# A change to a kernel

A Trainium2 kernel in raw Bass. Each change is traced through the code before it is run; then its result is given, and at the end why.

## The inputs

From the reference program:

~~~python
D_MODEL = 1024
BATCH = 1
SEQ = 512
DEPTH = 1
MIX_WIDTH = D_MODEL
ATT_WIDTH = MIX_WIDTH // 2
RWKV_WIDTH = MIX_WIDTH - ATT_WIDTH
HD_ATT = 64
H_ATT = ATT_WIDTH // HD_ATT
HD_RWKV = 64
H_RWKV = RWKV_WIDTH // HD_RWKV
Q_LORA = 256
KV_LATENT = 128
IDX_HEADS = 8
IDX_DIM = 64
TOPK_MAX = 256
Q_BLOCK = 128
NUM_BUCKETS = 32
MAX_DISTANCE = 128
DECAY_LORA = 64
AAA_LORA = 64
GATE_LORA = 160
GN_EPS = 64e-5
ATT_COLS = Q_LORA + KV_LATENT + IDX_DIM + IDX_HEADS
RWKV_COLS = 3 * RWKV_WIDTH + DECAY_LORA + AAA_LORA + GATE_LORA
IN_COLS = ATT_COLS + RWKV_COLS
D_FF = -(-8 * D_MODEL // 768) * 256
NORM_EPS = 1e-6
DEPTH_2 = 2
CHUNK = 64
RMS_EPS = 1e-6
D_FF_2 = 2816
POOL_WINDOWS = (2, 4, 8, 16)
POOL_GROUP = D_MODEL // 8
POOL_WIDTH = POOL_GROUP * len(POOL_WINDOWS)
FOX_HEADS = 8
FOX_HEAD_DIM = D_MODEL // (2 * FOX_HEADS)
FOX_WIDTH = FOX_HEADS * FOX_HEAD_DIM
AB_IN = POOL_WIDTH + 3 * FOX_WIDTH + FOX_HEADS
AB_MIX = POOL_WIDTH + FOX_WIDTH
MLA_HEADS = 16
MLA_V = 64
def setup_inputs(seed=0):
    out = dict(first_inputs(seed))
    for name, value in second_inputs(seed + 1).items():
        if name != "x":
            out[name + "_2"] = value
    return out
def setup_inputs(seed=0):
    import zlib
    import numpy as np
    out = dict(_drawn_inputs(seed))
    spreads = {}
    factors = {'mix_post_norm': 2.98,
     'ffn_post_norm': 3.696,
     'q_norm': 4.289,
     'kv_norm': 4.446,
     'idx_k_norm': 4.831,
     'w_decay_up': 8.0,
     'a0': 3.581,
     'k_k': 8.0,
     'k_a': 3.007,
     'ln_x_gain': 4.314,
     'ln_x_bias': 8.0,
     'mla_q_norm_2': 8.0,
     'mla_kv_norm_2': 8.0}
    for name, (base, spread) in spreads.items():
        noise = np.random.default_rng([zlib.crc32(name.encode()), seed]).standard_normal(out[name].shape)
        drawn = base * np.exp(spread * noise) if base else spread * noise
        out[name] = __import__('jax').numpy.asarray(drawn.astype(out[name].dtype))
    for name, factor in factors.items():
        out[name] = (out[name] * factor).astype(out[name].dtype)
    return out
~~~

## The kernel

This version passes the check below. Parts that the changes do not touch are left out, as marked.

~~~python
import math
from collections import namedtuple
from contextlib import ExitStack
import numpy as np
import concourse.bass as bass
from concourse import mybir
F32 = mybir.dt.float32
F32R = mybir.dt.float32r
I32 = mybir.dt.int32
ALU = mybir.AluOpType
ACT = mybir.ActivationFunctionType
AX = mybir.AxisListType
P = 128
T = 512
D = 1024
KD = D // P
# ... lines 17 to 19 left out
TB = T // P
C = 64
# ... lines 22 to 28 left out
RING = 4
WC = 256
SLOT = KD * WC
# ... lines 32 to 47 left out
    at, out = base, {}
# ... lines 49 to 63 left out
    def __init__(self):
        self.segments, self.order, self.n, self.mark, self.splits = {}, [], 0, 0, 0
    def add(self, name, count, src, marks=2, split=True):
        s = {"name": name, "n0": self.n, "count": count, "src": src, "marks": marks, "mark0": self.mark,
             "split": split, "split0": self.splits}
        self.segments[name] = s
        self.order.append(s)
        self.n += count
        self.mark += marks * count
        self.splits += count * split
# ... lines 74 to 78 left out
    def tile(self, name, c, k):
        s = self.segments[name]
        return s["mark0"] + k + 1 + s["marks"] * c
# ... lines 82 to 84 left out
class Core:
    def __init__(self, nc, ctx, io, plan):
        self.nc, self.ctx, self.io, self.plan = nc, ctx, io, plan
        sb = lambda name, shape, dt=F32: ctx.enter_context(nc.sbuf_tensor(name, shape, dt))
# ... lines 89 to 92 left out
        self.coef = sb("coef", [P, 64])
# ... lines 94 to 97 left out
        self.ring = sb("ring", [P, RING, SLOT])
        self.fh = self.fl = self.fx = None
        self.rs = sb("rs", [P, T])
        self.bank = [ctx.enter_context(nc.psum_tensor(f"bank{i}", [P, 512], F32)) for i in range(8)]
        self.loaded = [sem(f"chunk_loaded{i}") for i in range(RING)]
        self.tiles_done, self.high_done, self.low_done = sem("tiles_done"), sem("high_done"), sem("low_done")
        self.dsa_bias_in, self.dsa_weights_in, self.dsa_values_in = sem("dsa_bias_in"), sem("dsa_weights_in"), sem("dsa_values_in")
# ... lines 105 to 111 stand in the diff
        a, b = CONST[name]
        return self.const[:, a:b]
# ... lines 114 to 128 left out
        dst = self.ring[:, n % RING, 0:a * b].rearrange("p (a b) -> p a b", a=a)
        sp.dma_start(dst, src).then_inc(self.loaded[n % RING], 16)
class SumOfSquares:
    def __init__(self, K, st, tag, src, dst, bank):
        self.K, self.src, self.dst, self.bank = K, src, dst, bank
        self.s_sq, self.s_add, self.s_sum = st.sems(f"{tag}_squared", f"{tag}_added", f"{tag}_summed")
    def square(self, k):
        self.K.nc.scalar.activation(self.dst[k], self.src[k], ACT.Square).then_inc(self.s_sq, 1)
    def add(self, e, ops):
        d = self.dst
        for k in range(1, len(d) - 1):
            e.wait_ge(self.s_sq, k + 1)
            last = ops.tensor_tensor(d[0], d[0], d[k], ALU.add)
            if k < len(d) - 2:
                e.drain()
        if len(d) > 2:
            last.then_inc(self.s_add, 1)
    def columns(self, pe):
        K, d = self.K, self.dst
# ... lines 148 to 155 left out
        K = self.K
        K.nc.scalar.activation(K.warm[:, :], K.k("eps")[:, 0:1], ACT.Sqrt)
class Rstd:
    def __init__(self, K, st, tag, bank, out, width, sums=None):
        self.K, self.bank, self.out, self.width, self.sums = K, bank, out, width, sums
        self.col = st.sb(f"{tag}_root", [P, TB])
        self.value = K.bank[out][:, :]
        self.s_root, self.s_inv, self.s_out = st.sems(f"{tag}_root", f"{tag}_inverse", f"{tag}_spread")
    def root(self, act):
        K = self.K
        if self.sums:
            act.wait_ge(self.sums.s_sum, 1)
        K.nc.scalar.activation(self.col[:, :], K.bank[self.bank][:, 0:TB], ACT.Sqrt, bias=K.k("eps")[:, 0:1],
                               scale=1.0 / self.width).then_inc(self.s_root, 1)
    def invert(self, dve):
        dve.wait_ge(self.s_root, 1)
        self.K.nc.vector.reciprocal(self.col[:, :], self.col[:, :]).then_inc(self.s_inv, 1)
    def spread(self, pe):
        K = self.K
        pe.wait_ge(self.s_inv, 1)
        for b in range(TB):
            last = pe.matmul(K.bank[self.out][:, b * P:(b + 1) * P], self.col[:, b:b + 1].broadcast_to([P, P]), K.k("ident"),
                             start=True, stop=True)
        last.then_inc(self.s_out, 1)
def tiles_of(x):
    return [x[:, k, :] for k in range(KD)]
class Ahead:
    DONE = KD - 2
    def __init__(self, K, st, gain, exact=False):
        self.K, self.gain, self.exact = K, gain, exact
        self.s_sq, self.s_hh, self.s_lo, self.s_acc = st.sems("next_squared", "next_high", "next_low", "next_squares_added")
    def scalar(self, k):
        K = self.K
# ... lines 189 to 193 left out
        K = self.K
# ... lines 195 to 198 left out
    def add(self, pool):
        K = self.K
        for k in range(1, self.DONE):
            pool.wait_ge(self.s_sq, k + 1)
            K.nc.gpsimd.tensor_tensor(K.h[:, 0, :], K.h[:, 0, :], K.h[:, k, :], ALU.add)
            if k < self.DONE - 1:
                pool.drain()
            else:
                pool.drain().then_inc(self.s_acc, 1)
# ... lines 208 to 234 stand in the diff
            last = pe.matmul(K.bank[5][:, b * P:(b + 1) * P], self.col[:, b:b + 1].broadcast_to([P, P]), K.k("ident"), start=True, stop=True)
        last.then_inc(self.s_spread, 1)
# ... lines 237 to 253 stand in the diff
        self.acc, self.sq, self.scaled, self.cross = room[0:3], room[3:5], room[5:7], room[7:9]
        self.s_h, self.s_sq, self.s_cross, self.s_acc, self.s_pair, self.s_own, self.s_sum, self.s_root = st.sems(
            "h", "squared", "crossed", "added", "pair", "own_sums", "sums", "root")
    def scalar(self, n, bank):
        K, act = self.K, self.K.nc.scalar
# ... lines 259 to 267 left out
        K = self.K
# ... lines 269 to 274 left out
        K, c = self.K, self.coef(KD - 1)
# ... lines 276 to 290 left out
        K, last, ones = self.K, (KD - 1) % 2, self.K.k("ones")[:, 0:1]
        col = lambda a, b: K.bank[6][:, a:b]
        part = lambda x, b: x[:, b * P:(b + 1) * P]
# ... lines 294 to 307 left out
    def root(self, act):
        K = self.K
        act.wait_ge(self.s_own, 1)
        K.nc.scalar.activation(K.post_inv, K.bank[6][:, 0:8:2], ACT.Sqrt, bias=K.k("eps")[:, 0:1], scale=1.0 / D).then_inc(self.s_root, 1)
    def inverse(self, dve):
        dve.wait_ge(self.s_root, 1)
        self.K.nc.vector.reciprocal(self.K.post_inv, self.K.post_inv)
class MixNorm:
    def __init__(self, K, st, coef, gain, shift):
        self.K, self.coef, self.gain, self.shift = K, coef, gain, shift
        self.s_u, self.s_root, self.s_inv, self.s_post, self.s_norm, self.s_h = st.sems(
            "new_squares", "root", "inverse", "post_spread", "norm_spread", "normed")
    def spread(self, pe):
        K = self.K
        for col, bank, s, first in ((K.post_inv, 5, self.s_post, None), (K.next_inv, 7, self.s_norm, self.s_inv)):
            if first:
                pe.wait_ge(first, 1)
            for b in range(TB):
                last = pe.matmul(K.bank[bank][:, b * P:(b + 1) * P], col[:, b:b + 1].broadcast_to([P, P]), K.k("ident"), start=True, stop=True)
            last.then_inc(s, 1)
    def new_squares(self, dve):
        K, v = self.K, self.K.nc.vector
# ... lines 330 to 339 left out
    def root(self, act):
        K = self.K
        act.wait_ge(self.s_u, 1)
        K.nc.scalar.activation(K.next_inv, K.next_inv, ACT.Sqrt, bias=K.k("eps")[:, 0:1], scale=1.0 / D).then_inc(self.s_root, 1)
    def inverse(self, dve):
        dve.wait_ge(self.s_root, 1)
        self.K.nc.vector.reciprocal(self.K.next_inv, self.K.next_inv).then_inc(self.s_inv, 1)
    def update(self, dve, k):
        K, v = self.K, self.K.nc.vector
# ... lines 349 to 357 left out
    def high(self, act, k, dst):
        act.wait_ge(self.s_h, k + 1)
        return self.K.nc.scalar.activation(dst, self.K.h[:, k, :], ACT.Identity, bias=self.shift(k))
# ... lines 361 to 368 stand in the diff
        self.mix = MixNorm(K, st, *mix) if mix else None
        self.pieces = K.plan.segments[first]["n0"] if (defer or source or mix) and not self.prev else None
        if defer or mix:
            self.hh, self.hl = K.fh, K.fl
        elif sec.act:
# ... lines 374 to 391 stand in the diff
    def high(self, act, name, r, words=SLOT):
        K, s = self.K, self.K.plan.segments[name]
# ... lines 394 to 404 left out
    def low(self, dve, name, r, words=SLOT):
        K, s = self.K, self.K.plan.segments[name]
# ... lines 407 to 418 left out
    def mix_scalar(self, act, name):
        K, c = self.K, self.nc.scalar.copy
# ... lines 421 to 430 left out
        for k in range(KD):
# ... lines 432 to 449 stand in the diff
            if k:
# ... lines 451 to 456 stand in the diff
        n = self.pieces
        act.wait_ge(K.loaded[n % RING], 16 * (n // RING + 1))
        if n >= 2:
            act.wait_ge(K.tiles_done, K.plan.used(n - 2))
        for at, k in enumerate(source.order):
# ... lines 462 to 482 stand in the diff
            pe.wait_ge(self.s_wl, at // 2 + 1)
        pe.wait_ge(self.s_hl, at + 1)
        return self.hh[:, k, :], self.hl[:, k, :]
    def chunk(self, pe, name, r, width):
        K, s = self.K, self.K.plan.segments[name]
# ... lines 488 to 491 left out
        return tuple(w[:, n % 2, 0:k * width].rearrange("p (k n) -> p k n", n=width) for w in (self.wh, self.wl))
# ... lines 493 to 519 stand in the diff
                act.wait_ge(self.post.s_x, k + 1)
                self.nc.scalar.mul(self.hh[:, k, :], K.x[:, k, :], self.defer(k)).then_inc(self.s_hh, 1)
# ... lines 522 to 529 left out
    def features_deferred(self, dve, name):
        K, v = self.K, self.nc.vector
        a, b = Ahead.DONE, KD - 1
        if self.post:
            self.post.inverse(dve)
# ... lines 535 to 545 stand in the diff
            v.scalar_tensor_tensor(self.hl[:, k, :], K.x[:, k, :], self.defer(k), self.hh[:, k, :].bitcast(F32),
                                   ALU.mult, ALU.subtract).then_inc(self.s_hl2 if k % 2 else self.s_hl, 1)
# ... lines 548 to 554 left out
        K = self.K
# ... lines 556 to 558 left out
        K = self.K
# ... lines 560 to 562 left out
    def deferred_inverse(self, dve):
        K = self.K
        if self.defer:
# ... lines 566 to 591 stand in the diff
            return self.features_deferred(dve, name)
    def features_pool(self, pool):
        K = self.K
        if self.post:
            for k in range(1, KD):
                pool.wait_ge(self.s_sq, k + 1)
                ins = self.nc.gpsimd.tensor_tensor(K.h[:, 0, :], K.h[:, 0, :], K.h[:, k, :], ALU.add)
# ... lines 599 to 609 stand in the diff
                pe.wait_ge(self.s_wl, k // 2 + 1)
            pe.wait_ge(self.s_hl, k + 1)
# ... lines 612 to 625 left out
    last, n = None, 0
# ... lines 627 to 634 left out
        last = pe.matmul(out, al, bh, start=False, stop=stop and cur is None)
# ... lines 636 to 650 left out
        for m, (wh, wl) in enumerate(weights):
# ... lines 652 to 657 left out
        last = pe.matmul(out, a, b, start=start and n == 0, stop=stop and n == len(pairs) - 1)
    return last
def stage(K, name):
    st = ExitStack()
# ... lines 662 to 671 left out
    st.sem = sem
    st.sb = lambda n, shape, dt=F32: st.enter_context(nc.sbuf_tensor(f"{name}_{n}", shape, dt))
    st.sems = lambda *ns: [sem(n) for n in ns]
    return st
class Section:
    def __init__(self, K, name, hidden=False):
        self.K, self.st, self.parts, self.act = K, stage(K, name), [], None
        self.wh, self.wl = self.st.sb("wt_hi", [P, 2, SLOT], F32R), self.st.sb("wt_lo", [P, 2, SLOT], F32R)
        if hidden:
            self.act = (self.st.sb("act_hi", [P, 8, T], F32R), self.st.sb("act_lo", [P, 8, T], F32R),
                        self.st.sb("silu", [P, 2, T]), self.st.sb("act", [P, 2, T]))
    def part(self, name):
        return self.st.enter_context(stage(self.K, name))
    def add(self, part):
        if self.parts:
            self.parts[-1].follow = part.first
        part.lead, part.follow = not self.parts, None
        self.parts.append(part)
# ... lines 690 to 714 left out
    dst = rows[at:at + cnt, which, :]
# ... lines 716 to 737 left out
    def __init__(self, K, st, name, first, at=0, count=None, rows=(6, 7), turned=5):
        self.K, self.nc, self.name, self.first = K, K.nc, name, first
        self.seg = K.plan.segments[name]
        self.at, self.count, self.rows, self.turned = at, count or self.seg["count"], rows, turned
        self.row = st.sb("row", [P, 2, WC])
        self.zero = st.sb("mod_zero", [P, WC])
        self.s_silu, self.s_row, self.s_turned, self.s_clear = st.sems("silu_c", "row_out", "row_turned", "mod_cleared")
    def begin(self, pe):
        K = self.K
        pe.wait_ge(self.s_clear, 1)
        for b in self.rows:
            pe.matmul(K.bank[b][:, 0:WC], self.zero[:, 0:P], self.zero[:, :], start=True, stop=True)
        if self.first == 0:
            pe.wait_ge(self.s_silu, 1)
    def turn(self, pe, r):
        K = self.K
# ... lines 754 to 759 left out
        K = self.K
# ... lines 761 to 779 left out
        K = self.K
# ... lines 781 to 784 left out
        K = self.K
# ... lines 786 to 788 left out
        K, v, mod, coef = self.K, self.nc.vector, self.K.mod, self.K.coef
# ... lines 790 to 805 left out
        s_ident, s_x, s_zero, s_a, s_b, s_par, s_xt, s_xv, s_xa = st.sems(
            "ident", "x_in", "zero", "rows_a_turned", "rows_b_turned", "par", "x_turned", "x_vector", "x_scalar")
# ... lines 808 to 892 left out
        K.norm_value = R.value
THIRDS = (4, 4, 3)
LAG = 3
def ffn_chunk(g, u, d, c):
    t, r = divmod(c, 12)
    ups = 2 * THIRDS[t]
# ... lines 899 to 910 stand in the diff
    end = plan.segments[name]["count"]
# ... lines 912 to 914 left out
    def tensor(pe):
# ... lines 916 to 932 left out
        for t, c0, i0, steps in thirds:
            for p in range(steps):
                for which in range(2):
                    c, i = c0 + 2 * p + which, i0 + 2 * p
# ... lines 937 to 943 stand in the diff
                        last_m.then_inc(K.tiles_done, 1)
# ... lines 945 to 949 left out
            for d in range(4):
                wh, wl = S.chunk(pe, name, c0 + nf + d, WC)
# ... lines 952 to 956 left out
    def scalar(act):
# ... lines 958 to 960 left out
        else:
            if self.lead:
                S.high(act, name, 0)
            S.features_scalar(act, name)
        for t, c0, i0, steps in thirds:
# ... lines 966 to 971 stand in the diff
                elif c < end - 1 and c + 1 not in early:
                    S.high(act, name, c + 1, words(c + 1))
# ... lines 974 to 991 left out
                if t == 2 and sums and 2 * steps <= r < 2 * steps + 3:
                    for m in range(2):
                        k = 2 * (r - 2 * steps) + m
                        act.wait_ge(s_free, 16 + k + 1)
                        nc.scalar.activation(sums[k], K.h[:, k, :], ACT.Square).then_inc(s_sq, 1)
        if nxt or sums:
# ... lines 998 to 1004 stand in the diff
            S.features_vector(dve, lambda e: S.low(e, name, 0), name)
        for t, c0, i0, steps in thirds:
            for r in range(2 * steps + 4):
# ... lines 1008 to 1016 left out
                if r >= 2 * steps:
# ... lines 1018 to 1021 left out
                    for m in range(2):
# ... lines 1023 to 1029 left out
                        else:
                            v.tensor_tensor(to, bank, to, ALU.add).then_inc(s_free, 1)
# ... lines 1032 to 1039 stand in the diff
                elif r % 2 == 1:
                    dve.drain()
# ... lines 1042 to 1049 left out
    def gpsimd(pool):
# ... lines 1051 to 1055 left out
                nc.gpsimd.tensor_tensor(ah[:, f, :], a[:, i % 2, :], K.k("ones")[:, 0:1].broadcast_to([P, T]), ALU.mult)
# ... lines 1057 to 1060 left out
        if sums:
            for k in range(1, 6):
# ... lines 1063 to 1066 left out
                else:
                    pool.drain().then_inc(s_acc, 1)
    self = Bag()
# ... lines 1070 to 1083 stand in the diff
    mine = [scalar(t) for t in range(len(tiles))]
    if "sems" in extra:
        extra["sems"](st)
    if "box" in extra:
        extra["box"]["read"], extra["box"]["split"] = s_v, S
    chunks = []
    for t, (seg, j, _, _, _, _, _, words) in enumerate(tiles):
# ... lines 1091 to 1097 left out
    def tensor(pe):
        S.sums(pe)
        if source and source.front:
# ... lines 1101 to 1107 stand in the diff
                    last.then_inc(K.tiles_done, 1)
                continue
# ... lines 1110 to 1119 left out
    def evacuate(e, side, split):
        for n, (seg, j, words, members) in enumerate(chunks):
# ... lines 1122 to 1128 left out
            for t in members:
# ... lines 1130 to 1132 left out
                if mine[t] == side:
# ... lines 1134 to 1137 left out
                    ins = tiles[t][6](bank_of(t), "scalar" if side else "vector")
# ... lines 1139 to 1146 left out
    def scalar_side(act):
# ... lines 1148 to 1158 left out
        if nxt:
            K.nc.scalar.activation(K.warm[:, :], K.k("eps")[:, 0:1], ACT.Sqrt)
# ... lines 1161 to 1167 stand in the diff
            S.source_vector(dve)
        else:
# ... lines 1170 to 1186 left out
    self.first, self.done, self.ahead = chunks[0][:3], (s_v, mine.count(False)), nxt
# ... lines 1188 to 1190 left out
    sec = Section(K, name)
    linear_part(K, sec, name + "_", *args, **kwargs)
    sec.run()
def copier(nc, dst, scale=None):
# ... lines 1195 to 1199 left out
def scaled(K, dst, scale=None):
    v = K.nc.vector
    def go(bank, engine):
        rs = K.rs[0:bank.shape[0], 0:bank.shape[1]]
# ... lines 1204 to 1209 left out
    return lambda S, pe, w, wait: ((S.feature(pe, k, wait, slice(b * P, (b + 1) * P)), (w[0][:, k, :], w[1][:, k, :]))
                                   for k in range(KD))
# ... lines 1212 to 1219 stand in the diff
def finish_part(K, sec, gain):
    nc = K.nc
    st, prev = sec.part("finish"), sec.parts[-1]
    out, col = K.h[:, :, :].rearrange("p (t half) n -> p t (half n)", half=2), st.sb("col", [P, TB])
    s_h, s_sq, s_add, s_sum, s_root, s_inv, s_t, s_cv, s_ca, s_d = st.sems(
# ... lines 1225 to 1285 left out
    self.first = None
    self.sync, self.tensor, self.scalar, self.vector, self.gpsimd = sync, tensor, scalar, vector, lambda pool: None
    sec.add(self)
def in_proj_stage(K, M, norm, room, wiq):
    nc, plan, io = K.nc, K.plan, K.io
    w_in = io["w_in"][0].rearrange("(k p) n -> p k n", p=P)
    box = {}
# ... lines 1293 to 1298 left out
    tiles = [("in_q", 0, m, WC, feature_pairs(m * P), (P, T), copier(nc, M.cq[:, m, :]), SLOT) for m in range(2)]
# ... lines 1300 to 1304 left out
    for n, (seg, m, width, rows, dst) in enumerate((("in_lora", 0, WC, P, M.wa), ("in_lora", 1, WC, P, M.g), ("in_lora2", 0, 32, 32, M.g2))):
        tiles.append((seg, 0, m, width, feature_pairs(m * P, rows), (rows, T), shifted(15 + n, rows, 12 + n, dst[0:rows, :]), KD * width))
        mus.append(12 + n)
    def sems(st):
# ... lines 1309 to 1313 left out
        box["col"] = st.sb("col", [P, 12])
        (box["wik_in"], box["part_done"], box["zero"], box["ik_pe"], box["ik"], box["sq"], box["sums"], box["root"], box["inv"],
         box["spread"], box["normed"], box["iq_pe"], box["iq"], box["dots"], box["relu"], box["acc"], box["scored"], box["masked"]) = st.sems(
# ... lines 1317 to 1322 left out
    sq = (room[:, 0, :], room[:, 1, :], room[:, 2, :], M.g[:, :])
    latents = (M.cq[:, 0, :], M.cq[:, 1, :], M.ckv[:, :], M.ik[:, :])
    iq, relu = room[:, 0, :].rearrange("p (n t) -> p n t", t=P), (room[:, 1, :], room[:, 2, :])
# ... lines 1326 to 1331 stand in the diff
        dve.wait_ge(box["ik_pe"], 1)
        for half in (slice(0, 64), slice(64, P)):
# ... lines 1334 to 1344 left out
    def sums():
        pe.wait_ge(box["sq"], 4)
        for at, tiles_in in ((0, (0, 1)), (4, (2,)), (8, (3,))):
            for b in range(TB):
                product(pe, K.bank[7][:, at + b:at + b + 1], [(sq[n][:, b * P:(b + 1) * P], K.k("ones")[:, 0:1]) for n in tiles_in])
        for b in range(TB):
            last = pe.transpose(K.bank[7][:, 16 + 8 * b:24 + 8 * b], box["iwt"][:, b * P:(b + 1) * P], K.k("ident")[0:8, 0:8])
        last.then_inc(box["sums"], 1)
# ... lines 1353 to 1360 left out
    def spread(at, bank):
        for b in range(TB):
            last = pe.matmul(K.bank[bank][:, b * P:(b + 1) * P], box["col"][:, at + b:at + b + 1].broadcast_to([P, P]), K.k("ident"), start=True, stop=True)
        return last
# ... lines 1365 to 1401 left out
    def add(four):
        dve.wait_ge(box["relu"], 2 * four + 2)
        for h in range(4 * four, 4 * four + 4):
# ... lines 1405 to 1407 left out
            else:
                dve.scalar_tensor_tensor(score, part, w, score, ALU.mult, ALU.add).then_inc(box["acc"], 1)
# ... lines 1410 to 1416 stand in the diff
    def search(part):
# ... lines 1418 to 1426 left out
    def before(dve):
# ... lines 1428 to 1430 left out
    def helper(e, t, bank):
        seg, j, m, _, _, shape, _, _ = tiles[t]
# ... lines 1433 to 1436 left out
        e.wait_ge(K.tiles_done, plan.tile(seg, j, m))
        if t >= 5:
# ... lines 1439 to 1450 stand in the diff
    for h in range(8):
# ... lines 1452 to 1460 left out
def dsa_front_stage(K, A, M, y):
    nc, io = K.nc, K.io
    with stage(K, "front") as st:
# ... lines 1464 to 1466 left out
        shifted = A.o
# ... lines 1468 to 1471 left out
        wg, wg2, root = st.sb("wg", [P, 512]), st.sb("wg2", [32, 512]), st.sb("root", [P, 4, 8])
# ... lines 1473 to 1848 left out
def out1_stage(K, A, y, coef, room):
    nc = K.nc
    sec = Section(K, "out1")
    s_value, = sec.part("value").sems("value")
    def front(pe):
# ... lines 1854 to 1860 stand in the diff
def mixer1(K, norm, coef):
    nc = K.nc
    with ExitStack() as st:
        sb = lambda n, shape: st.enter_context(nc.sbuf_tensor(n, shape, F32))
# ... lines 1865 to 1867 left out
        A = Bag()
# ... lines 1869 to 2187 left out
    def sems(st):
        (box["w"], box["wh"], box["wl"], box["pe"], box["sum"], box["root"], box["inv"], box["tables"], box["z"], box["exp"], box["e1"],
         box["ln"], box["F"], box["pool"], box["pp"], box["pooled"]) = st.sems(
            "wf", "wf_high", "wf_low", "f", "token_sum", "token_root", "token_inverse", "tables", "z", "exp", "e1",
            "ln", "F", "window", "pool_product", "pool_out")
        box["hi"], box["lo"] = st.sb("wf_hi", [P, KD, 8], F32R), st.sb("wf_lo", [P, KD, 8], F32R)
        box["col"] = st.sb("col", [P, TB])
        box["window"], box["wp"], box["acc"] = st.sb("window", [P, 4, 16]), st.sb("wp", [P, 4, P]), st.sb("acc", [P, 2, T + PAD])
        box["e"], box["l"], box["ff"], box["pick"] = K.h[0:8, 1, :], K.h[0:8, 2, :], K.h[0:104, 3, :], st.sb("pick", [104, 4])
# ... lines 2197 to 2513 left out
def mla_tensors(K, ctx):
    sb = lambda n, shape: ctx.enter_context(K.nc.sbuf_tensor(n, shape, F32))
# ... lines 2516 to 2532 left out
def build(nc, io):
# ... lines 2534 to 2567 left out
    with ExitStack() as ctx:
        K = Core(nc, ctx, io, plan)
        par, coef, mod = K.p, K.coef, K.mod
        gain = lambda name, at=0: lambda i: par(name, at + i)
# ... lines 2572 to 2576 left out
        with ExitStack() as feat:
# ... lines 2578 to 2580 left out
            ffn_part(K, sec, "ffn2", True, defer=gain("norm_ffn_2"), ahead=gain("norm_mix_2"),
                     post=(lambda i: coef[:, 32 + i:33 + i], B3.tiles[0], B3.tiles[1:3]))
# ... lines 2583 to 2589 stand in the diff
            sec.run()
        mla_attention(K, B3)
        with ExitStack() as feat:
# ... lines 2593 to 2599 stand in the diff
def const_table():
# ... lines 2601 to 2645 left out
def kernel(**inputs):
# ... lines 2647 to 2650 left out
    for name in INS + list(TABLES):
        a = np.ascontiguousarray(inputs[name] if name in inputs else TABLES[name]())
        arrays[f"in_{name}"] = a
        io[name] = nc.dram_tensor(f"in_{name}", a.shape, mybir.dt.from_np(a.dtype), kind="ExternalInput").ap()
    io["out"] = nc.dram_tensor("out", (1, T, D), F32, kind="ExternalOutput").ap()
# ... lines 2656 to 2658 left out
~~~

## The check

Each version is built for the chip and then run in the instruction-level simulator with its race detector on. The run must end, and the outputs must be finite and agree with the reference within bounds. A version can fail by a data race, a semaphore race, a deadlock, NaN or inf, wrong values, a read of memory that it has not written, or a refusal by the build. The simulator fills memory that was never written with NaN and refuses most reads of bytes that still belong to an earlier tile.

## Change 1, to the kernel above

~~~diff
--- before.py
+++ after.py
@@ -105,7 +105,7 @@
         self.dsa_index_in = sem("dsa_index_in")
         self.issued = 0
         self.const_in = sem("const_in")
-        self.sum_bank = self.norm_value = None
+        self.norm_value = None
     def features(self, ctx, name):
         self.fh, self.fl = (ctx.enter_context(self.nc.sbuf_tensor(f"{name}_{n}", [P, KD, T], F32R)) for n in ("hi", "lo"))
     def k(self, name):
@@ -208,27 +208,23 @@
 class PostNorm:
     def __init__(self, K, st, coef, acc, sq):
         self.K, self.coef, self.acc, self.sq, self.col = K, coef, acc, sq, st.sb("post_col", [P, TB])
-        self.s_sq, self.s_add, self.s_sum, self.s_root, self.s_inv, self.s_spread, self.s_x = st.sems(
-            "post_squared", "post_added", "post_summed", "post_root", "post_inverse", "post_spread", "x")
+        self.s_sq, self.s_sum, self.s_root, self.s_inv, self.s_spread, self.s_x = st.sems(
+            "post_squared", "post_summed", "post_root", "post_inverse", "post_spread", "x")
     def squares(self, act, prev):
         K = self.K
         act.wait_ge(prev.s_acc, 1)
         for m in range(2):
             act.wait_ge(prev.done[0], prev.done[1] - 1 + m)
             K.nc.scalar.activation(self.sq[m], K.h[:, KD - 2 + m, :], ACT.Square).then_inc(self.s_sq, 1)
-    def add(self, dve):
-        v = self.K.nc.vector
-        for m in range(2):
-            dve.wait_ge(self.s_sq, m + 1)
-            ins = v.tensor_tensor(self.acc, self.acc, self.sq[m], ALU.add)
-            if m == 0:
-                dve.drain()
-        ins.then_inc(self.s_add, 1)
-    def sums(self, pe):
-        K = self.K
-        pe.wait_ge(self.s_add, 1)
-        for b in range(TB):
-            last = pe.matmul(K.bank[6][:, b:b + 1], self.acc[:, b * P:(b + 1) * P], K.k("ones")[:, 0:1], start=True, stop=True)
+    def sums(self, pe, prev):
+        K = self.K
+        pe.wait_ge(prev.s_acc, 1)
+        pe.wait_ge(prev.done[0], prev.done[1] - 2)
+        for m, x in enumerate([self.acc] + list(self.sq)):
+            if m:
+                pe.wait_ge(self.s_sq, m)
+            for b in range(TB):
+                last = pe.matmul(K.bank[4][:, b:b + 1], x[:, b * P:(b + 1) * P], K.k("ones")[:, 0:1], start=m == b == 0, stop=m == 2 and b == TB - 1)
         last.then_inc(self.s_sum, 1)
         pe.wait_ge(self.s_inv, 1)
         for b in range(TB):
@@ -237,17 +233,19 @@
     def root(self, act):
         K = self.K
         act.wait_ge(self.s_sum, 1)
-        K.nc.scalar.activation(self.col[:, :], K.bank[6][:, 0:TB], ACT.Sqrt, bias=K.k("eps")[:, 0:1], scale=1.0 / D).then_inc(self.s_root, 1)
+        K.nc.scalar.activation(self.col[:, :], K.bank[4][:, 0:TB], ACT.Sqrt, bias=K.k("eps")[:, 0:1], scale=1.0 / D).then_inc(self.s_root, 1)
     def inverse(self, dve):
         dve.wait_ge(self.s_root, 1)
         self.K.nc.vector.reciprocal(self.col[:, :], self.col[:, :]).then_inc(self.s_inv, 1)
-    def update(self, dve, k):
-        K, v = self.K, self.K.nc.vector
+    def scale(self, dve, k):
+        K = self.K
         if k == 0:
             dve.wait_ge(self.s_spread, 1)
-        v.scalar_tensor_tensor(K.bank[4 + 2 * (k % 2)][:, :], K.h[:, k, :], self.coef(k), K.bank[5][:, :], ALU.mult, ALU.mult)
+        K.nc.vector.scalar_tensor_tensor(K.bank[4 + 2 * (k % 2)][:, :], K.h[:, k, :], self.coef(k), K.bank[5][:, :], ALU.mult, ALU.mult)
         dve.drain()
-        v.tensor_tensor(K.x[:, k, :], K.bank[4 + 2 * (k % 2)][:, :], K.x[:, k, :], ALU.add).then_inc(self.s_x, 1)
+    def add(self, k):
+        K = self.K
+        K.nc.vector.tensor_tensor(K.x[:, k, :], K.bank[4 + 2 * (k % 2)][:, :], K.x[:, k, :], ALU.add).then_inc(self.s_x, 1)
 class MixSums:
     def __init__(self, K, st, coef, room):
         self.K, self.coef = K, coef
@@ -361,8 +359,8 @@
     def low(self, dst, high, k):
         return self.K.nc.vector.scalar_tensor_tensor(dst, self.K.h[:, k, :], self.shift(k), high.bitcast(F32), ALU.add, ALU.subtract)
 class Split:
-    def __init__(self, K, sec, st, first, norm=None, defer=None, post=None, source=None, mix=None):
-        self.K, self.nc, self.norm, self.defer, self.source = K, K.nc, norm, defer, source
+    def __init__(self, K, sec, st, first, defer=None, post=None, source=None, mix=None):
+        self.K, self.nc, self.defer, self.source = K, K.nc, defer, source
         self.prev = sec.parts[-1] if sec.parts else None
         self.made = 0 if post else Ahead.DONE
         self.post = PostNorm(K, st, *post) if post else None
@@ -374,18 +372,12 @@
             self.hh, self.hl = sec.act[:2]
         else:
             self.hh, self.hl = st.sb("feat_hi", [P, KD, T], F32R), st.sb("feat_lo", [P, KD, T], F32R)
-        if norm:
-            self.s_h, = st.sems("normed")
-            self.value, K.norm_value = K.norm_value, None
-            if self.value is None:
-                self.rstd = Rstd(K, st, "norm", K.sum_bank, 7, D)
-                self.value = self.rstd.value
-            else:
-                self.rstd = None
-        elif defer:
+        if defer:
             self.s_wh, self.s_wl, self.s_sq, self.s_add, self.s_sum, self.s_root, self.s_rs = st.sems(
                 "first_high", "first_low", "squared", "added", "summed", "root", "inverse")
         self.wh, self.wl = sec.wh, sec.wl
+        if source:
+            source.begin(st)
         if source or mix:
             self.s_wh, self.s_wl = st.sems("first_high", "first_low")
         self.s_hh, self.s_hl, self.s_hl2 = st.sems("feat_high", "feat_low_even", "feat_low_odd")
@@ -432,18 +424,19 @@
             if k == 1:
                 self.high(act, name, 1)
             self.mix.high(act, k, self.hh[:, k, :]).then_inc(self.s_hh, 1)
-    def mix_vector(self, dve, name):
-        K, v = self.K, self.nc.vector
+    def mix_pool(self, pool):
+        K = self.K
         n = self.pieces
-        self.mix.new_squares(dve)
         for j in range(4):
             part = slice(2 * j * WC, 2 * (j + 1) * WC)
-            dve.wait_ge(self.s_wh, j + 1)
-            v.tensor_tensor(self.wl[:, n % 2, part], K.ring[:, n % RING, part], self.wh[:, n % 2, part].bitcast(F32),
-                            ALU.subtract).then_inc(self.s_wl, 1)
-            if j == 1:
-                self.mix.inverse(dve)
-        dve.drain().then_inc(K.low_done, 1)
+            pool.wait_ge(self.s_wh, j + 1)
+            self.nc.gpsimd.tensor_tensor(self.wl[:, n % 2, part], K.ring[:, n % RING, part], self.wh[:, n % 2, part].bitcast(F32),
+                                         ALU.subtract).then_inc(self.s_wl, 1)
+        pool.drain().then_inc(K.low_done, 1)
+    def mix_vector(self, dve, name):
+        K = self.K
+        self.mix.new_squares(dve)
+        self.mix.inverse(dve)
         for k in range(KD + 1):
             if k < KD:
                 self.mix.update(dve, k)
@@ -451,6 +444,7 @@
                 dve.wait_ge(self.s_hh, k)
                 self.mix.low(self.hl[:, k - 1, :], self.hh[:, k - 1, :], k - 1).then_inc(self.s_hl, 1)
             if k == 2:
+                dve.wait_ge(K.low_done, K.plan.segments[name]["split0"] + 1)
                 self.low(dve, name, 1)
     def source_scalar(self, act):
         K, source, c = self.K, self.source, self.nc.scalar.copy
@@ -462,21 +456,22 @@
             if at % 2 == 0:
                 part = slice(k * WC, (k + 2) * WC)
                 c(self.wh[:, n % 2, part], K.ring[:, n % RING, part]).then_inc(self.s_wh, 1)
-            if source.ready(k):
-                act.wait_ge(*source.ready(k))
-            c(self.hh[:, k, :], source.tile(k)).then_inc(self.s_hh, 1)
+            source.high(act, k, self.hh[:, k, :]).then_inc(self.s_hh, 1)
         act.drain().then_inc(K.high_done, 1)
     def source_vector(self, dve):
         K, source, v = self.K, self.source, self.nc.vector
         n = self.pieces
+        source.make(dve, source.order[0])
         for at, k in enumerate(source.order):
             if at % 2 == 0:
                 part = slice(k * WC, (k + 2) * WC)
                 dve.wait_ge(self.s_wh, at // 2 + 1)
                 v.tensor_tensor(self.wl[:, n % 2, part], K.ring[:, n % RING, part], self.wh[:, n % 2, part].bitcast(F32),
                                 ALU.subtract).then_inc(self.s_wl, 1)
+            if at + 1 < KD:
+                source.make(dve, source.order[at + 1])
             dve.wait_ge(self.s_hh, at + 1)
-            v.tensor_tensor(self.hl[:, k, :], source.tile(k), self.hh[:, k, :].bitcast(F32), ALU.subtract).then_inc(self.s_hl, 1)
+            source.low(k, self.hl[:, k, :], self.hh[:, k, :].bitcast(F32)).then_inc(self.s_hl, 1)
         dve.drain().then_inc(K.low_done, 1)
     def source_feature(self, pe, at, k):
         if at % 2 == 0:
@@ -493,27 +488,14 @@
     def squares(self, act):
         if self.post:
             self.post.squares(act, self.prev)
-        if self.norm and self.rstd:
-            self.rstd.root(act)
     def sums(self, pe):
         if self.post:
-            self.post.sums(pe)
+            self.post.sums(pe, self.prev)
         if self.mix:
             self.mix.spread(pe)
-        if self.norm and self.rstd:
-            self.rstd.spread(pe)
-    def invert(self, dve):
+    def features_scalar(self, act, name=None):
+        K = self.K
         if self.post:
-            self.post.add(dve)
-        if self.norm and self.rstd:
-            self.rstd.invert(dve)
-    def features_scalar(self, act, name=None):
-        K = self.K
-        if self.norm:
-            for k in range(KD):
-                act.wait_ge(self.s_h, k + 1)
-                self.nc.scalar.copy(self.hh[:, k, :], K.h[:, k, :]).then_inc(self.s_hh, 1)
-        elif self.post:
             self.high(act, name, 1)
             self.post.root(act)
             for k in range(KD):
@@ -535,11 +517,13 @@
             self.low(dve, name, 1)
             for k in range(KD + 1):
                 if k < KD:
-                    self.post.update(dve, k)
+                    self.post.scale(dve, k)
                 if k:
                     dve.wait_ge(self.s_hh, k)
                     v.scalar_tensor_tensor(self.hl[:, k - 1, :], K.x[:, k - 1, :], self.defer(k - 1), self.hh[:, k - 1, :].bitcast(F32),
                                            ALU.mult, ALU.subtract).then_inc(self.s_hl2 if k % 2 == 0 else self.s_hl, 1)
+                if k < KD:
+                    self.post.add(k)
             return
         for k in (a, b):
             dve.wait_ge(self.s_hh, k - a + 1)
@@ -566,26 +550,7 @@
             dve.wait_ge(self.s_root, 1)
             K.nc.vector.reciprocal(K.rs[:, :], K.rs[:, :]).then_inc(self.s_rs, 1)
             dve.drain()
-    def normed_vector(self, dve):
-        K, v = self.K, self.nc.vector
-        gain, shift = self.norm
-        if self.rstd:
-            dve.wait_ge(self.rstd.s_out, 1)
-        for k in range(KD):
-            ins = v.scalar_tensor_tensor(K.h[:, k, :], K.x[:, k, :], gain(k), self.value, ALU.mult, ALU.mult)
-            if shift:
-                dve.drain()
-                ins = v.tensor_scalar(K.h[:, k, :], K.h[:, k, :], shift(k), None, ALU.add)
-            ins.then_inc(self.s_h, 1)
-            if k % 2 == 1:
-                dve.wait_ge(self.s_hh, k)
-                v.tensor_tensor(self.hl[:, k - 1, :], K.h[:, k - 1, :], self.hh[:, k - 1, :].bitcast(F32), ALU.subtract).then_inc(self.s_hl, 1)
-            if k == 1:
-                self.first_low(dve)
     def features_vector(self, dve, first_low, name=None):
-        self.first_low = first_low
-        if self.norm:
-            return self.normed_vector(dve)
         if self.defer:
             if not self.prev:
                 first_low(dve)
@@ -599,11 +564,8 @@
                 if k < KD - 1:
                     pool.drain()
             ins.then_inc(self.s_add, 1)
-        if not self.norm:
-            return
-        for k in range(1, KD, 2):
-            pool.wait_ge(self.s_hh, k + 1)
-            self.nc.gpsimd.tensor_tensor(self.hl[:, k, :], K.h[:, k, :], self.hh[:, k, :].bitcast(F32), ALU.subtract).then_inc(self.s_hl2, 1)
+        if self.mix:
+            self.mix_pool(pool)
     def feature(self, pe, k, wait, cols=slice(0, T)):
         if wait and self.mix:
             if k % 2 == 0:
@@ -899,12 +861,12 @@
     if r < ups:
         return (g, u)[r % 2][:, :, (r // 2) * WC + 4 * WC * t:(r // 2 + 1) * WC + 4 * WC * t]
     return d[:, 8 * t:8 * t + ups, (r - ups) * WC:(r - ups + 1) * WC]
-def ffn_part(K, sec, name, residual, norm=None, defer=None, ahead=None, exact=False, post=None, sums=None, mix=None):
+def ffn_part(K, sec, name, residual, defer=None, ahead=None, exact=False, post=None, sums=None, mix=None):
     nc, plan = K.nc, K.plan
     st = sec.part(name)
-    S = Split(K, sec, st, name, norm, defer, post, mix=mix)
+    S = Split(K, sec, st, name, defer, post, mix=mix)
     ah, al, g, a = sec.act
-    s_gate, s_silu, s_act, s_al, s_free, s_sq, s_acc = st.sems("gate_scaled", "silu", "act", "act_low", "out_read", "out_squared", "squares_added")
+    s_raw, s_gate, s_silu, s_act, s_al, s_free, s_sq, s_acc = st.sems("gate_out", "gate_scaled", "silu", "act", "act_low", "out_read", "out_squared", "squares_added")
     early = (2,) if post or mix else (1,)
     nxt = Ahead(K, st, ahead, exact) if ahead else None
     thirds = [(t, 12 * t, 8 * t, steps) for t, steps in enumerate(THIRDS)]
@@ -937,7 +899,9 @@
                     if c < 2 and (post or mix):
                         continue
                     wh, wl = S.chunk(pe, name, c, WC)
-                    if i >= 2:
+                    if post and c == 2:
+                        pe.wait_ge(s_raw, 2)
+                    elif i >= 2:
                         pe.wait_ge(s_act if which else s_gate if defer else s_silu, i)
                     for last_m in product3_two(pe, [K.bank[2 * which + m][:, :] for m in range(2)],
                                                [(two(wh, wl, k), lambda k=k: S.feature(pe, k, c == 0)) for k in range(KD)]):
@@ -966,6 +930,9 @@
             for r in range(2 * steps + 4):
                 c = c0 + r
                 if c == 0:
+                    for m in range(2 if post else 0):
+                        act.wait_ge(K.tiles_done, plan.tile(name, c, m))
+                        nc.scalar.copy(g[:, m, :], K.bank[m][:, :]).then_inc(s_raw, 1)
                     for n in early:
                         S.high(act, name, n)
                     S.deferred_root(act)
@@ -998,7 +965,6 @@
             K.nc.scalar.activation(K.warm[:, :], K.k("eps")[:, 0:1], ACT.Sqrt)
     def vector(dve):
         v = nc.vector
-        S.invert(dve)
         if mix:
             S.mix_vector(dve, name)
         else:
@@ -1032,8 +998,11 @@
                 elif r % 2 == 0 and defer:
                     dve.drain()
                     for m in range(2):
-                        dve.wait_ge(K.tiles_done, plan.tile(name, c, m))
-                        v.tensor_tensor(g[:, m, :], K.bank[m][:, :], K.rs[:, :], ALU.mult).then_inc(s_gate, 1)
+                        if post and c == 0:
+                            dve.wait_ge(s_raw, m + 1)
+                        else:
+                            dve.wait_ge(K.tiles_done, plan.tile(name, c, m))
+                        v.tensor_tensor(g[:, m, :], g[:, m, :] if post and c == 0 else K.bank[m][:, :], K.rs[:, :], ALU.mult).then_inc(s_gate, 1)
                     for m in range(2):
                         dve.wait_ge(s_silu, i0 + r + m + 1)
                         v.tensor_tensor(g[:, m, :], g[:, m, :], K.rs[:, :], ALU.mult)
@@ -1070,14 +1039,14 @@
     self.first, self.done, self.ahead, self.s_acc, self.hidden_read = (name, 0), (s_free, 8 * len(THIRDS)), nxt, s_acc, (s_al, 2 * sum(THIRDS))
     self.sync, self.tensor, self.scalar, self.vector, self.gpsimd = sync, tensor, scalar, vector, gpsimd
     sec.add(self)
-def linear_part(K, sec, name, tiles, banks=8, scalar=lambda t: t % 2 == 1, extra=None, source=None, norm=None, defer=None, ahead=None, sums=None):
+def linear_part(K, sec, name, tiles, banks=8, scalar=lambda t: t % 2 == 1, extra=None, source=None, defer=None, ahead=None, sums=None):
     nc, plan = K.nc, K.plan
     extra = extra or {}
     shift = source.shift if source else 0
     bank_of = lambda t: K.bank[(t + shift) % banks][0:tiles[t][5][0], 0:tiles[t][5][1]]
     at = lambda e, t: extra[e][t]() if e in extra and t in extra[e] else None
     st = sec.part(name)
-    S = Split(K, sec, st, tiles[0][0], norm, defer, source=source)
+    S = Split(K, sec, st, tiles[0][0], defer, source=source)
     s_v, s_s = st.sems("vector_out", "scalar_out")
     nxt = Ahead(K, st, ahead) if ahead else None
     sums = MixSums(K, st, *sums) if sums else None
@@ -1101,7 +1070,7 @@
             source.front(pe)
         for seg, j, _, members in chunks:
             w = S.chunk(pe, seg, j, tiles[members[0]][3])
-            if source and j == 0:
+            if source and (seg, j) == chunks[0][:2]:
                 two = lambda k: [(w[0][:, k, m * P:(m + 1) * P], w[1][:, k, m * P:(m + 1) * P]) for m in range(2)]
                 for last in product3_two(pe, [bank_of(0), bank_of(1)], [(two(k), lambda at=at, k=k: S.source_feature(pe, at, k))
                                                                          for at, k in enumerate(source.order)]):
@@ -1161,7 +1130,6 @@
         if "scalar" in extra:
             extra["scalar"](act)
     def vector(dve):
-        S.invert(dve)
         if sums:
             sums.pair(dve)
         if source:
@@ -1212,8 +1180,37 @@
 def out_tiles(name, evac):
     return [(name, n // 2, n % 2, WC, feature_pairs((n % 2) * P), (P, T), evac(n), SLOT) for n in range(KD)]
 class Source:
-    def __init__(self, tile, order=range(KD), ready=lambda k: None, front=None, shift=0):
-        self.tile, self.order, self.ready, self.front, self.shift = tile, order, ready, front, shift
+    def __init__(self, nc, tile, order=range(KD), ready=lambda k: None, front=None, shift=0):
+        self.nc, self.tile, self.order, self.ready, self.front, self.shift = nc, tile, order, ready, front, shift
+    def begin(self, st):
+        pass
+    def make(self, dve, k):
+        pass
+    def high(self, act, k, dst):
+        if self.ready(k):
+            act.wait_ge(*self.ready(k))
+        return self.nc.scalar.copy(dst, self.tile(k))
+    def low(self, k, dst, high):
+        return self.nc.vector.tensor_tensor(dst, self.tile(k), high, ALU.subtract)
+class NormedSource:
+    order, front, shift = range(KD), None, 0
+    def __init__(self, K, gain, bias, value):
+        self.K, self.gain, self.bias, self.value = K, gain, bias, value
+    def begin(self, st):
+        self.s_h, self.s_whole = st.sems("normed", "shifted")
+    def make(self, dve, k):
+        K = self.K
+        K.nc.vector.scalar_tensor_tensor(K.h[:, k, :], K.x[:, k, :], self.gain(k), self.value, ALU.mult, ALU.mult).then_inc(self.s_h, 1)
+    def high(self, act, k, dst):
+        act.wait_ge(self.s_h, k + 1)
+        return self.K.nc.scalar.activation(dst, self.K.h[:, k, :], ACT.Identity, bias=self.bias(k))
+    def low(self, k, dst, high):
+        return self.K.nc.vector.scalar_tensor_tensor(dst, self.K.h[:, k, :], self.bias(k), high, ALU.add, ALU.subtract)
+    def whole(self, pool, s_hl):
+        K = self.K
+        for k in range(KD):
+            pool.wait_ge(s_hl, k + 1)
+            K.nc.gpsimd.tensor_scalar(K.h[:, k, :], K.h[:, k, :], self.bias(k), None, ALU.add).then_inc(self.s_whole, 1)
 def out_part(K, sec, name, source, ahead):
     linear_part(K, sec, name, out_tiles(name, lambda n: lambda bank, engine: K.nc.vector.tensor_tensor(K.x[:, n, :], bank, K.x[:, n, :], ALU.add)),
                 scalar=lambda t: False, source=source, ahead=ahead)
@@ -1326,6 +1323,7 @@
     score = room[:, 3, 0:2 * P]
     def ik_product():
         pe.wait_ge(box["wik_in"], 16)
+        pe.wait_ge(source.s_whole, KD)
         product(pe, K.bank[6][0:72, :], [(box["wik"][:, k, :], K.h[:, k, :]) for k in range(KD)]).then_inc(box["ik_pe"], 1)
     def ik_out():
         dve.wait_ge(K.const_in, 16)
@@ -1410,7 +1408,8 @@
             dve.drain()
         if four:
             dve.sem_inc(box["scored"], 1)
-    def causal(pool):
+    def on_pool(pool):
+        source.whole(pool, box["split"].s_hl)
         pool.wait_ge(box["scored"], 1)
         nc.gpsimd.affine_select(out=score[:, P:2 * P], in_=score[:, P:2 * P], compare_op=ALU.is_ge, fill=CAUSAL_FILL, base=0,
                                 pattern=[[-1, P]], channel_multiplier=1).then_inc(box["masked"], 1)
@@ -1439,12 +1438,13 @@
             e.wait_ge(box["read"], t - 1)
         nc.scalar.activation(box["part"][0:shape[0], t % 2, 1:T + 1], bank[0:shape[0], :], ACT.Copy,
                              scale=K.p("mu_rkv", mus[t])[0:shape[0], :]).then_inc(box["part_done"], 1)
+    source = NormedSource(K, *norm, K.norm_value)
     linear_stage(K, "inproj", tiles, banks=6, scalar=lambda t: False,
-                 extra={"sems": sems, "box": box, "sync": sync, "before": before, "helper": helper, "pool": causal,
+                 extra={"sems": sems, "box": box, "sync": sync, "before": before, "helper": helper, "pool": on_pool,
                         "at_tensor": {3: ik_product, 4: sums, 5: spread_latents, 6: spread_ik, 7: lambda: dots(0), 8: lambda: dots(1)},
                         "at_scalar": {3: squares, 4: roots, 6: iq_out, 7: lambda: relus(0), 8: lambda: relus(1)},
                         "at_vector": {3: ik_out, 4: inverses, 5: norm_latents, 6: norm_ik, 8: lambda: add(0), 9: lambda: add(1),
-                                      **{10 + n: lambda n=n: search(n) for n in range(4)}}}, norm=norm)
+                                      **{10 + n: lambda n=n: search(n) for n in range(4)}}}, source=source)
 IDX_D = 64
 def dsa_loads(K, A, sp):
     io = K.io
@@ -1854,7 +1854,7 @@
         pe.wait_ge(K.dsa_values_in, 16 * 8)
         for h in range(8):
             pe.matmul(K.bank[h // 2][(h % 2) * 64:(h % 2) * 64 + 64, :], A.wuv[:, h, :], A.out[h], start=True, stop=True).then_inc(s_value, 1)
-    source = Source(lambda k: K.bank[k][:, :] if k < 4 else y[:, k, :], (4, 5, 6, 7, 0, 1, 2, 3),
+    source = Source(nc, lambda k: K.bank[k][:, :] if k < 4 else y[:, k, :], (4, 5, 6, 7, 0, 1, 2, 3),
                     lambda k: (s_value, 2 * k + 2) if k < 4 else None, front, 4)
     linear_part(K, sec, "out1", out_tiles("out1", lambda n: None), scalar=lambda t: True, source=source, sums=(coef, room))
     sec.run()
@@ -2583,7 +2583,7 @@
             sec.run()
             mixer2(K, gain("norm_mix_2"))
             sec = Section(K, "dense2", hidden=True)
-            out_part(K, sec, "ab_out", Source(lambda k: K.h[:, k, :]), gain("norm_ffn_2", 8))
+            out_part(K, sec, "ab_out", Source(nc, lambda k: K.h[:, k, :]), gain("norm_ffn_2", 8))
             ffn_part(K, sec, "ffn3", True, defer=gain("norm_ffn_2", 8), ahead=gain("norm_ffn_2", 16))
             ffn_part(K, sec, "ffn4", True, defer=gain("norm_ffn_2", 16), ahead=gain("norm_mix_2", 8))
             mla_in_part(K, sec, B3, gain("norm_mix_2", 8))
@@ -2593,7 +2593,7 @@
             K.features(feat, "last_feat")
             K.fx = B3.tiles
             sec = Section(K, "dense3", hidden=True)
-            out_part(K, sec, "mla_out", Source(lambda k: K.h[:, k, :]), gain("norm_ffn_2", 24))
+            out_part(K, sec, "mla_out", Source(nc, lambda k: K.h[:, k, :]), gain("norm_ffn_2", 24))
             ffn_part(K, sec, "ffn5", True, defer=gain("norm_ffn_2", 24), ahead=gain("norm_final_2"), exact=True)
             finish_part(K, sec, gain("norm_final_2"))
             sec.run()
~~~

### Trace

1. Hunks in order.
 - `Core`: `sum_bank` goes.
 - `PostNorm`: `s_add` and the DVE add go. PE sums three tiles into bank 4 columns 0:4; `update` splits into `scale` and `add`.
 - `Split`: `norm` goes, `source.begin(st)` comes. `mix_pool` moves the first chunk's `wl` to GpSimd and increments `K.low_done` there. `source_scalar` and `source_vector` call `make`, `high`, `low`.
 - `invert`, `normed_vector` and the pool half of the norm path go.
 - `ffn_part`: `s_raw`; ACT copies banks 0 and 1 into `g` for chunk 0 when `post`.
 - `linear_part`: the first chunk is tested by `(seg, j) == chunks[0][:2]`.
 - `Source` gets `nc`; `NormedSource` is new, with `whole` on GpSimd writing `K.h`.
 - in_proj: `ik_product` waits `s_whole`; pool extra becomes `on_pool`. The three `Source(` calls gain `nc`.

2. PostNorm sums, PSUM bits. The loop runs m=0..2, b=0..3, with `start=m == b == 0`. Trip (0,0) has start and clears the bits of bank 4 on all four quadrants, since the output has 128 partitions. Trips (0,1) to (0,3) find clear bits on their columns and overwrite. Trips with m=1 and 2 find set bits and add. The Trainium skill's PSUM page states this rule (a write without first_mm overwrites where clear, adds where set), and the columns are disjoint. The four sums come out as acc + sq0 + sq1. The old in-place DVE add is thus replaced exactly.

3. Are the three operands ready? `acc` is completed by the previous part's `pool.drain().then_inc(s_acc, 1)`, and PE waits `prev.s_acc` 1. `sq[0]` comes from ACT with `s_sq` 1, waited at m=1; `sq[1]` with 2, waited at m=2. `s_sum` is on the last matmul, and matmuls complete in order. No printed line waits for the removed `s_add`.

4. Is bank 4 free while DVE may still be reading the last two outputs? PE waits `prev.done[1] - 2` = 24 - 2 = 22, so only outputs 22 and 23 may be pending. The down-product bank lines are left out. With eight outputs per third through the four banks that gate and up do not use (gate/up take 0..3), outputs 22 and 23 fall on 6 and 7 in natural rotation, and 20 and 21 on 4 and 5. The wait of 22 fits that rotation. Next, ACT `root` reads bank 4 after `s_sum`, and DVE `scale(0)` overwrites it only after `s_spread`, which follows `s_inv` and `s_root`. Ordered.

5. `scale`/`add` order. k=0: scale into bank 4, drain, add(0), s_x=1. k=1: scale into bank 6, drain, wait `s_hh` 1, low(0) reads x[0], add(1). The hh copy of 0 needs s_x 1, already given, so there is no cycle. k=2: scale writes bank 4 again; add(0), its reader, lies before the drain of k=1. k=7: scale(7), low(6), add(7) gives s_x 8. k=8: wait `s_hh` 8, low(7). Each add reads its bank after the drain in its own scale. ACT's later squares into `K.h[k]` follow s_x, which is past the drain after scale(k) read it. Closed.

6. `s_raw`. ACT at c=0 waits tiles 0 and 1 of chunk 0, then copies banks 0 and 1 into `g`. Could this hang? Chunks 0 and 1 need `high(0)`, `high(1)`, hh and hl, all issued earlier; `high(2)` comes after but PE does not need it for chunk 0. PE at c=2 (which=0, i=2) waits `s_raw` 2 before reusing banks 0 and 1, and DVE no longer reads those banks for chunk 0: `g[:, m, :] if post and c == 0`. c=3 takes the `elif` with `s_act` 2; c=4 waits `s_gate` 4, two increments per pair from DVE, unchanged in number. The RMS scale is still applied, by g * rs.

7. Does ACT's write to `g` collide with the previous ffn's DVE use of `g`? DVE's earlier uses precede drains and the output evacuations, and ACT waited `s_free` 24 in `squares`. Later, silu waits on `s_gate`, and DVE reads g after `s_raw` m+1. Ordered.

8. `mix_pool`. For j=0..3 pool waits `s_wh` j+1 and writes `wl` columns 512j to 512(j+1). All operands are in SBUF, legal on GpSimd; the F32R output was already written there in the removed norm path. `low_done` gets its increment from a drain. Could two engines' increments mix? DVE at k=2 waits `split0 + 1` before `low(dve, name, 1)`, so the pool increment comes first. `pieces` exists only when `not self.prev`, so the part opens its section, after the former section's work. The reuse of the ring slot still follows the same semaphore.

9. mix_vector without the drain. `inverse` waits `s_root`, which waits `s_u` of `new_squares`; PE waits `s_inv` before the second spread. `update` reads the spread banks; its own waits are left out but are untouched. ACT's root does not depend on pool. No cycle is visible.

10. `NormedSource` hand run. make(0) gives s_h 1. ACT at=0: copies weights k=0,1 (`s_wh` 1), waits s_h 1, writes hh[0], s_hh 1. DVE: wl part, make(1), wait s_hh 1, low(0), and so on to at=7, where no make follows. low(k) reads `K.h[k]` after s_hh k+1, which ACT gave only after s_h k+1, so the same-engine read-after-write is held by semaphores. Values: hh = round(h+b), hl = h+b-hh. Right.

11. Who needs the shifted `K.h`? `ik_product` does. Pool `whole` waits s_hl k+1 (both readers of h[k] done), adds the bias in place, and increments `s_whole`; PE waits 8. Every visible s_hl increment in this part is from `low`, in order 0..7. Pool's later wait for `scored` comes after `whole`, so there is no cycle. The old odd-tile `s_hl2` is not needed, as `source_feature` waits `s_hl` at+1 for all eight.

12. The value bank. `K.norm_value` is an `Rstd` value from an earlier stage, read once at `NormedSource(K, *norm, K.norm_value)`. Tiles here use banks 0..5, and `ik_product` writes bank 6 only after all makes. Bank 7 is written by `sums` after `sq` 4. Safe for either bank.

13. Names and the first chunk. `source` is bound before `linear_stage`, and closures read it only when emitted; `begin` runs in `Split`. `chunks[0][:2]` is (in_q, 0) with two WC-wide members, banks 0 and 1, matching `product3_two`. The old test `j == 0` would have caught `in_lora` too; the new test does not. The at_tensor keys start at 3, so the `continue` skips none. The place where `extra["before"]` is emitted is left out, so whether the source branch reaches it cannot be closed.

14. Weighing: no printed line gives a race, cycle or wrong value. The riskiest new access is the bank 4 accumulation beside the last evacuations, closed by `pe.wait_ge(prev.done[0], prev.done[1] - 2)` under the inferred rotation; next is `whole` rewriting `K.h`, closed by the waits on `s_hl` and `s_whole`. The residue is the left-out branch code. The forecast is a pass.

Verdict before the run: it passes the check (chance of passing: 79 in 100).

### Result

The version passed the check. It also gave the right result on a Trainium2 chip.

## Why change 1 passed

A near version failed with a semaphore race:

~~~text
SemaphoreRace: DVE (I-10679) increments semaphore 106:low_done from 15 to 16 and is not ordered after SP (I-6710)'s wait for it >= 15, which can be met by Pool (I-11284) (incremented it to 15) and also by this update: on hardware the wait may pass after either.
~~~

From that version to this one:

~~~diff
--- before.py
+++ after.py
@@ -435,4 +435,5 @@
         pool.drain().then_inc(K.low_done, 1)
     def mix_vector(self, dve, name):
+        K = self.K
         self.mix.new_squares(dve)
         self.mix.inverse(dve)
@@ -444,5 +445,5 @@
                 self.mix.low(self.hl[:, k - 1, :], self.hh[:, k - 1, :], k - 1).then_inc(self.s_hl, 1)
             if k == 2:
-                dve.wait_ge(self.s_wl, 4)
+                dve.wait_ge(K.low_done, K.plan.segments[name]["split0"] + 1)
                 self.low(dve, name, 1)
     def source_scalar(self, act):
~~~

The change splits the increments of `K.low_done` over two engines. In a part with `mix`, the first chunk's `wl` is now written on GpSimd, and `pool.drain().then_inc(K.low_done, 1)` counts it. DVE counts the next chunk through `self.low(dve, name, 1)`.

Queue order alone does not order these two increments, so without a further wait a wait for the first count could be met by either. The passing version closes this with `dve.wait_ge(K.low_done, K.plan.segments[name]["split0"] + 1)` before `self.low`: DVE cannot give the second count until Pool has given the first.

The near version waited `dve.wait_ge(self.s_wl, 4)` at that place. That count shows Pool's four subtractions complete, but not the later increment on Pool's drain. The message names this pair: Pool (I-11284) takes `low_done` to 15, DVE (I-10679) from 15 to 16, and SP (I-6710) waits for 15 and could be met by either.

The rule comes from the message and the repair: an increment that could also meet a wait must be ordered after that wait or after the increment meant to meet it. What the unordered counts would have done on the chip was not run; the passing version gave the right result there.

The trace in hindsight. The forecast was right. Step 8 decided it: it asked whether two engines' increments could mix and closed that with the wait for `split0 + 1`. Step 14 nevertheless ranked the bank 4 sums and `whole` as riskiest. Step 4 rested on an inferred rotation of the output banks, step 13 on left-out branch code, and step 9 on left-out waits; the passing run settles these for the simulator, and the chip gave the right result.

To carry over. When one chunk's share of a shared counting semaphore moves to another engine, check that the next engine to increment is ordered after that semaphore's own earlier count or after the wait meant for it (here by a wait on that count), since a wait on a data semaphore that is raised before the count does not order the count.
